# A change to a kernel

A Trainium2 kernel in raw Bass. Each change is traced through the code before it is run; then its result is given, and at the end why.

## The inputs

From the reference program:

~~~python
D_MODEL = 1024
BATCH = 1
SEQ = 512
DEPTH = 2
N_BRANCHES = 4
BRANCH_WIDTH = D_MODEL // 4
HEAD_DIM = 64
N_HEADS = BRANCH_WIDTH // HEAD_DIM
HGRN_CHUNK = 64
IDX_HEADS = 8
IDX_DIM = 32
TOPK_MAX = 256
Q_BLOCK = 128
ROPE_THETA = 10000.0
RWKV_W_LORA = 32
RWKV_A_LORA = 32
RWKV_V_LORA = 32
RWKV_G_LORA = 64
RWKV_COLS = 3 * BRANCH_WIDTH + RWKV_W_LORA + RWKV_A_LORA + RWKV_G_LORA
D_FF = 4 * D_MODEL
NORM_EPS = 1e-6
RWKV_GN_EPS = 64e-5
MASK_VALUE = -1e30
COL_SIZES = (
    BRANCH_WIDTH, BRANCH_WIDTH, BRANCH_WIDTH, BRANCH_WIDTH,
    BRANCH_WIDTH, BRANCH_WIDTH, BRANCH_WIDTH,
    IDX_HEADS * IDX_DIM, IDX_DIM, IDX_HEADS,
    RWKV_COLS,
    BRANCH_WIDTH, BRANCH_WIDTH, BRANCH_WIDTH, N_HEADS,
    N_BRANCHES * D_MODEL,
)
IN_COLS = sum(COL_SIZES)
kernel_name = 'hybrid_gated_hgrn2_dsa_rwkv7_fox'
F32 = jnp.float32
_drawn_inputs = setup_inputs
def setup_inputs(seed: int = 0) -> dict:
    key = jax.random.key(seed)
    ks = jax.random.split(key, 32)
    W = BRANCH_WIDTH
    def nrm(k, shape, scale):
        return scale * jax.random.normal(k, shape, F32)
    def gain(k, n):
        return 1.0 + nrm(k, (DEPTH, n), 0.02)
    return {
        'x': nrm(ks[0], (BATCH, SEQ, D_MODEL), 1.0),
        'norm_mix_pre': gain(ks[1], D_MODEL),
        'norm_mix_post': gain(ks[2], D_MODEL),
        'norm_mlp_pre': gain(ks[3], D_MODEL),
        'norm_mlp_post': gain(ks[4], D_MODEL),
        'w_in': nrm(ks[5], (DEPTH, D_MODEL, IN_COLS), D_MODEL ** -0.5),
        'w_branch': nrm(ks[6], (DEPTH, N_BRANCHES, W, D_MODEL), W ** -0.5),
        'w_out': nrm(ks[7], (DEPTH, D_MODEL, D_MODEL), D_MODEL ** -0.5),
        'hgrn_lb_logits': nrm(ks[8], (DEPTH, W), 1.0),
        'hgrn_norm_w': gain(ks[9], HEAD_DIM),
        'fox_f_bias': 2.0 + nrm(ks[10], (DEPTH, N_HEADS), 0.5),
        'rwkv_mu': jax.random.uniform(ks[11], (DEPTH, RWKV_COLS), F32),
        'rwkv_w0': -3.0 + nrm(ks[12], (DEPTH, W), 1.0),
        'rwkv_w2': nrm(ks[13], (DEPTH, RWKV_W_LORA, W), 0.5 * RWKV_W_LORA ** -0.5),
        'rwkv_a0': nrm(ks[14], (DEPTH, W), 0.5),
        'rwkv_a2': nrm(ks[15], (DEPTH, RWKV_A_LORA, W), RWKV_A_LORA ** -0.5),
        'rwkv_g2': nrm(ks[16], (DEPTH, RWKV_G_LORA, W), RWKV_G_LORA ** -0.5),
        'rwkv_k_k': 0.85 + nrm(ks[17], (DEPTH, W), 0.05),
        'rwkv_k_a': 1.0 + nrm(ks[18], (DEPTH, W), 0.05),
        'rwkv_r_k': nrm(ks[19], (DEPTH, N_HEADS, HEAD_DIM), 0.1),
        'rwkv_ln_w': gain(ks[20], W),
        'rwkv_ln_b': nrm(ks[21], (DEPTH, W), 0.02),
        'rwkv_v0': nrm(ks[22], (DEPTH - 1, W), 0.5),
        'rwkv_v1': nrm(ks[23], (DEPTH - 1, W, RWKV_V_LORA), W ** -0.5),
        'rwkv_v2': nrm(ks[24], (DEPTH - 1, RWKV_V_LORA, W), RWKV_V_LORA ** -0.5),
        'w_up': nrm(ks[25], (DEPTH, D_MODEL, D_FF), D_MODEL ** -0.5),
        'w_down': nrm(ks[26], (DEPTH, D_FF, D_MODEL), D_FF ** -0.5),
    }
def setup_inputs(seed=0):
    import zlib
    import numpy as np
    out = dict(_drawn_inputs(seed))
    spreads = {}
    factors = {'norm_mlp_pre': 2.72,
     'norm_mlp_post': 2.907,
     'hgrn_norm_w': 13.517,
     'rwkv_ln_w': 19.107,
     'rwkv_ln_b': 18.539,
     'norm_mix_post': 2.749,
     'fox_f_bias': 5.521,
     'rwkv_r_k': 4.058}
    for name, (base, spread) in spreads.items():
        noise = np.random.default_rng([zlib.crc32(name.encode()), seed]).standard_normal(out[name].shape)
        drawn = base * np.exp(spread * noise) if base else spread * noise
        out[name] = jnp.asarray(drawn.astype(out[name].dtype))
    for name, factor in factors.items():
        out[name] = (out[name] * factor).astype(out[name].dtype)
    return out
~~~

## The kernel

This version passes the check below. Parts that the changes do not touch are left out, as marked.

~~~python
import numpy as np
import concourse.bass as bass
from concourse import mybir
from contextlib import ExitStack
LAYERS, T, D = 2, 512, 1024
P = 128
KT = D // P
W = D // 4
HD = 64
H = W // HD
NT = T // P
FT = W // P
IH, IDIM, TOPK = 8, 32, min(256, T // 4)
# ... lines 14 to 19 left out
HT = T // 2
HALF = [slice(n * HT, (n + 1) * HT) for n in range(2)]
# ... lines 22 to 26 left out
SM_IK, SM_F, SM_IW = 0, 32, 64
# ... lines 28 to 78 left out
    at = 0
    def place(key, steps, limit):
        nonlocal at
        at = max(at, min(at + steps, END[INDEX[limit]]))
# ... lines 83 to 86 left out
        at = max(at, end)
# ... lines 88 to 150 left out
CC, _n = {}, 0
for name, n in (("ones", P), ("eps", 1), ("ident", P), ("blk", P), ("roth", P), ("roti", P), ("rep", P), ("reprot", P),
                ("cneg", P), ("slt", P), ("sle", P), ("sgt", P), ("sel", H), ("seg", T)):
    CC[name] = _n
# ... lines 155 to 158 left out
def constants():
# ... lines 160 to 176 left out
    sel = np.zeros((P, H))
# ... lines 178 to 194 left out
class Signal:
    def __init__(self, handle, name, per_layer):
        self.handle, self.name, self.per_layer, self.count = handle, name, per_layer, 0
    def at(self, layer, k):
        return self.handle, layer * self.per_layer + k
    def up(self, times=1):
        self.count += times
        return self.handle, 1
def trunk_kernel(nc, x_in, wproj, wmerge, wrest, par_in, con_in, mask_in, rope_in, out):
# ... lines 204 to 206 left out
    MUL, ADD, SUB = ALU.mult, ALU.add, ALU.subtract
    ctx = ExitStack()
    with ctx:
        def sb(name, shape, dt=f32):
            return ctx.enter_context(nc.sbuf_tensor(name, shape, dt))
        signals = []
        def signal(name, per_layer):
            signals.append(Signal(ctx.enter_context(nc.semaphore(name)), name, per_layer))
            return signals[-1]
        x = sb("x", [P, KT, T])
        hn = [sb(f"hn_{n}", [P, KT, T], f32r) for n in ("hi", "lo")]
        y = [sb(f"y_{n}", [P, 2, FT, T], f32r) for n in ("hi", "lo")]
        whi = sb("w_hi", [P, SLOTS, CH], f32r)
        wlo0 = nc.sbuf_base
        wraw = sb("w_raw", [P, SLOTS, CH])
        assert nc.sbuf_base == wlo0 + SLOTS * CH * 4
        wlo = nc.alloc_sbuf_tensor_at("w_lo", [P, SLOTS, CH], f32r, offset=wlo0)
# ... lines 224 to 228 left out
        slab0 = nc.sbuf_base
        slab = sb("slab", [P, 20, FT * T])
        assert nc.sbuf_base == slab0 + 20 * FT * T * 4
        wx = [nc.alloc_sbuf_tensor_at(f"wx_{n}", [P, 2, CH], dt, offset=slab0 + i * FT * T * 4)
# ... lines 233 to 242 stand in the diff
        rstd = sb("rstd", [P, T])
        small = sb("small", [P, T])
        iw = sb("iw", [P, NT, IH])
        st = sb("st", [P, FT, HD])
        lb = sb("lb", [P, 2, FT])
        col = sb("col", [P, 8, 8])
        rstd_t = sb("rstd_t", [P, NT])
        npre = sb("next_pre", [P, KT])
        v1st = sb("v1st", [P, FT, T])
        ps = [ctx.enter_context(nc.psum_tensor(f"bank{i}", [P, 512], f32)) for i in range(8)]
        def S(i, half=None):
            v = slab[:, i, :].rearrange("p (t n) -> p t n", t=FT)
            return v if half is None else v[:, half, :]
        def C(name, lo=0, hi=P, n=P):
            return con[lo:hi, CC[name]:CC[name] + n]
        def pcol(name, i=0, lo=0, hi=P):
            return par[lo:hi, PC[name] + i:PC[name] + i + 1]
        def gain_col(name, m):
            return npre[:, m:m + 1] if name == "npre" else pcol(name, m)
        def heads(ap):
            return ap.rearrange("p (h t) -> p h t", h=H)
        def over_heads(ap):
            return ap[:, None, :].to_broadcast([P, H, P])
# ... lines 266 to 269 left out
        def level_half(side, k, n, half):
            m = (side * len(LEVELS) + k) * P
            v = halves(msk[:, m:m + P], n, half)
            return v[:, None, :, :].to_broadcast([P, H, P // (2 * n), n])
        def level(side, k):
            m = (side * len(LEVELS) + k) * P
# ... lines 276 to 282 left out
        v2w = par[0:32, NPAR + 320:NPAR + 576]
        once = ctx.enter_context(nc.semaphore("tables_loaded"))
        ones_loaded = ctx.enter_context(nc.semaphore("ones_loaded"))
        par_first = ctx.enter_context(nc.semaphore("params_first_loaded"))
# ... lines 287 to 292 stand in the diff
        rope_in_ = signal("rope_loaded", 16)
        w_arrived = [ctx.enter_context(nc.semaphore(f"weights_arrived_{s}")) for s in range(SLOTS + 2)]
        par_loaded = signal("params_loaded", 32)
        x_tiles = signal("x_updated", 4 * KT)
        dense_done = signal("dense_done", UNITS)
        w_hi_done = signal("weights_hi_ready", CHUNKS)
        w_split = signal("weights_split", CHUNKS)
        act_took = signal("act_took_dense", ACT0)
# ... lines 301 to 307 stand in the diff
        o_sq = signal("out_squared", KT + 4)
        d_sq = signal("down_squared", KT + 4)
        out_half = signal("out_first_half_done", 4)
        down_half = signal("down_first_half_done", 4)
        down_half_took = signal("down_first_half_added", 4)
        sumsq = signal("sum_of_squares", 6)
# ... lines 314 to 319 stand in the diff
        h_hi = signal("h_hi_ready", 4 * KT)
        h_ready = signal("h_ready", 4 * KT)
        h_raw = signal("h_normalized_raw", KT)
        h_norm_hi = signal("h_normalized_hi", KT)
# ... lines 324 to 356 left out
        at_lg = signal("logits_ready", 32)
# ... lines 358 to 366 left out
        d_c = signal("d_cumulated", 1)
        d_bc = signal("d_cumulated_broadcast", H)
# ... lines 369 to 420 left out
        def _(sp):
# ... lines 422 to 427 left out
            def load_x(i):
                n, k0, k1 = X_PARTS[i]
                sp.dma_start(x[:, k0:k1, HALF[n]], x_rows[:, k0:k1, HALF[n]]).then_inc(x_loaded[i], 16)
# ... lines 431 to 441 left out
            sp.dma_start(con[:, NHEAD:NCON], con_in[:, NHEAD:NCON]).then_inc(once, 16)
# ... lines 443 to 473 left out
            for i in range(4):
                n, k0, k1 = i // 2, i % 2 * 4, i % 2 * 4 + 4
                sp.wait_ge(x_tiles.handle, LAYERS * 4 * KT + n * KT + k1)
                sp.dma_start(out_rows[:, k0:k1, HALF[n]], x[:, k0:k1, HALF[n]]).then_inc(stored, 16)
            sp.wait_ge(stored, 64)
        @block.tensor
        def _(pe):
            pe.wait_ge(ones_loaded, 16)
            pe.wait_ge(cleared, 1)
            mm = pe.matmul
            with pe.Fori(0, LAYERS) as L:
# ... lines 485 to 534 left out
                def enter():
                    for n in range(2):
                        for pair in range(2):
                            if n == 0:
                                pe.wait_ge(*w_split.at(L, 2 * pair + 2))
                            for k in range(KT):
                                if pair == 0:
                                    pe.wait_ge(*h_ready.at(L, n * KT + k + 1))
                                for d in (2 * pair, 2 * pair + 1):
                                    ins = product3(bank(d)[:, HALF[n]], weights(d, k), [v[:, k, HALF[n]] for v in u], k == 0, k == KT - 1)
                                    if n == 1 and k == KT - 1:
                                        ins.then_inc(*dense_done.up())
                                if (n, pair, k) == (1, 1, 3):
                                    pe.wait_ge(*entry_added.at(L, 1))
                                    mm(ps[5][:, :], C("ones"), xsq[:, 0, :]).then_inc(*sumsq.up())
                    step[0] = END[3]
                def half_sum(b, n, first, last, *terms):
                    for k, term in enumerate(terms):
                        ins = mm(ps[b][:, HALF[n]], C("ones"), term[:, HALF[n]], start=first and k == 0, stop=last and k == len(terms) - 1)
                    if last:
                        ins.then_inc(*sumsq.up())
                def attention(which, q, k, v, pt):
                    base = 16 * which
                    def logits(p):
# ... lines 559 to 563 left out
                        for side in range(2):
                            lo = side * HD
                            ins = mm(ps[4 + side][:, 0:n], q[lo:lo + HD, t, b * P:(b + 1) * P], k[lo:lo + HD, t, 0:n],
                                     start=True, stop=last)
                            if last:
# ... lines 569 to 575 stand in the diff
                            pe.wait_ge(*at_pt.at(L, base + i))
                        for j in range(i // H + 1):
                            ins = pe.transpose(ps[6][:, j * P:(j + 1) * P], S(6 + i % 4 // 2, i % 2)[:, j * P:(j + 1) * P],
                                               C("ident"))
                        ins.then_inc(*at_tr.up())
                    def outputs(p):
# ... lines 582 to 586 left out
                        for j in range(b + 1):
                            for side in range(2):
                                i, h = 2 * p + side, 2 * t + side
                                ins = mm(ps[7][side * HD:(side + 1) * HD, o0:o0 + P], v[:, j, h * HD:(h + 1) * HD],
# ... lines 591 to 612 left out
                def lora_out(i_, b):
                    lo = i_ // FT * 32
# ... lines 615 to 627 left out
                for lv in range(8):
                    dense(("a_level", lv))
                    pe.wait_ge(*a_ops.at(L, lv + 1))
                    for pair in (0, 2):
                        if lv:
                            pe.wait_ge(*a_sc_used.at(L, (lv - 1) * NT + pair + 2))
                        for i in range(4):
                            c, t = pair + i // 2, i % 2
                            cs = slice(c * P, (c + 1) * P)
                            for b in (pair, pair + 1):
                                lo = (b % 2) * HD
# ... lines 639 to 659 left out
                v_ = slab[:, 4, :].rearrange("p (c n) -> p c n", c=NT)
                kh_ = slab[:, 7, :].rearrange("p (c n) -> p c n", c=NT)
                pe.wait_ge(*act_took.at(L, TAKEN_BY["act"][INDEX[("ai", 1)]]))
                for c in range(NT):
# ... lines 664 to 667 left out
                    for t in range(FT):
                        for h in (2 * t, 2 * t + 1):
                            lo = (h % 2) * HD
# ... lines 671 to 676 left out
                    for h in range(H):
                        lo, t = (h % 2) * HD, h // 2
# ... lines 679 to 684 left out
                for t in range(FT):
                    mm(ps[4 + t][:, :], C("blk"), S(19, t), start=True, stop=True).then_inc(*a_ss.up())
# ... lines 687 to 693 left out
                for r, (src, t, con_name) in enumerate(((8, 0, "roth"), (8, 1, "roth"), (9, 0, "roth"), (9, 1, "roth"),
# ... lines 695 to 697 left out
                    mm(ps[4 + r % 2][:, :], C(con_name), S(src, t), start=True, stop=True).then_inc(*b_rot.up())
                    dense(("b_rope", r))
                mm(ps[6][:, :], C("rep", 0, IDIM), small[0:IDIM, :], start=True, stop=True).then_inc(*b_rep.up())
                pe.wait_ge(*b_rope.at(L, 5))
                mm(ps[4][:, :], C("reprot", 0, IDIM), small[0:IDIM, :], start=True, stop=True).then_inc(*b_rot.up())
# ... lines 703 to 706 left out
                for b in range(1, NT):
                    for t in range(2):
                        if n_ix:
                            pe.wait_ge(*b_relu.at(L, n_ix))
                        for j in range(4):
                            lo = j * IDIM
                            mm(ps[4 + j][:, 0:(b + 1) * P], S(11)[lo:lo + IDIM, t, b * P:(b + 1) * P],
                               S(0, 1)[lo:lo + IDIM, 0:(b + 1) * P], start=True, stop=True).then_inc(*b_ix.up())
# ... lines 715 to 737 left out
                for t in range(FT):
                    pe.wait_ge(*c_sq.at(L, t + 1))
                    mm(ps[4 + t][:, :], C("blk"), S(5, t), start=True, stop=True).then_inc(*c_ss.up())
                dense(("c_prep", 0))
                for t in range(FT):
                    pe.wait_ge(*c_vgs.at(L, 2))
                    pe.wait_ge(*c_bsq.at(L, 1 + t))
                    mm(ps[6 + t][:, :], C("blk"), S(0, t), start=True, stop=True).then_inc(*c_ss.up())
# ... lines 746 to 762 left out
                for c in range(NT):
                    cs = slice(c * P, (c + 1) * P)
                    for i, ops in ((0, ((BB, AA), (KK, AA))), (2, ((BB, RT), (KK, RT))), (4, ((AA, BB),))):
# ... lines 766 to 771 left out
                        for m, (a_, b_) in enumerate(ops):
                            for t in range(FT):
                                for side in range(2):
                                    lo = side * HD
# ... lines 776 to 809 left out
                    for t in range(FT):
                        for side in range(2):
                            lo = side * HD
# ... lines 813 to 830 left out
                    def pair(t):
                        for side in range(2):
                            h = 2 * t + side
                            yield slice(side * HD, side * HD + HD), slice(h * HD, (h + 1) * HD), slice(h * P, (h + 1) * P)
                    for t in range(FT):
                        ts_ = slice(t * P, (t + 1) * P)
                        for ls, hs, hp in pair(t):
                            mm(ps[6][ls, ts_], st[ls, t, :], RT[ls, t, cs], start=True, stop=False)
                        for ls, hs, hp in pair(t):
                            mm(ps[6][ls, ts_], U_[:, hs], RBm[:, hp], start=False, stop=False)
                        for ls, hs, hp in pair(t):
                            ins = mm(ps[6][ls, ts_], tm[2][:, c, hs], RKm[:, hp], start=False, stop=True)
                    ins.then_inc(*c_y.up())
                    for t in range(FT):
                        ts_ = slice(t * HD, (t + 1) * HD)
                        for ls, hs, hp in pair(t):
                            mm(ps[7][ls, ts_], tm[1][:, c, hs], U_[:, hs], start=True, stop=False)
                        for ls, hs, hp in pair(t):
                            ins = mm(ps[7][ls, ts_], tm[0][:, c, hs], tm[2][:, c, hs], start=False, stop=True)
# ... lines 850 to 853 left out
                for t in range(FT):
                    mm(ps[4 + t][:, :], C("blk"), S(3, t), start=True, stop=True).then_inc(*c_mean.up())
                dense(("c_norm", 0))
                for t in range(FT):
# ... lines 858 to 860 left out
                    mm(ps[6 + t][:, :], C("blk"), S(5, t), start=True, stop=True).then_inc(*c_var.up())
                dense(("c_norm", 1))
                for t in range(FT):
                    pe.wait_ge(*c_cen.at(L, 1))
                    mm(ps[4 + t][:, :], lora[64:128, t * P:(t + 1) * P], S(15, 0)[64:128, :], start=True, stop=True)\
                        .then_inc(*c_g.up())
# ... lines 867 to 876 stand in the diff
                attention(1, S(10), S(11), slab[:, 12, :].rearrange("p (c n) -> p c n", c=NT), 8)
                dense("branches")
                outs = INDEX[("out", 0)]
                o0 = CHUNK_OF[outs]
# ... lines 881 to 896 left out
                        ins = out_rows_of(m, k)
                    ins.then_inc(*dense_done.up())
                for n in range(2):
# ... lines 900 to 923 stand in the diff
                def ready(q, b, j):
                    pe.wait_ge(*w_split.at(L, q * 16 + (MLP_CHUNK0 + 16 * b + j + 1)))
                    pe.wait_ge(*dve_took.at(L, q * 16 + (DVE0 + 16 * b + j - 3)))
                def units(q, b, times, j0, j1):
                    for j in range(j0, j1):
                        ready(q, b, j)
                        for k in range(KT):
                            if j == 8:
                                pe.wait_ge(*u_ready.at(L, q * 8 + (8 * b + k + 1)))
                            ins = unit(q, b, j, k, hn if j < 8 else u)
                        ins.then_inc(*dense_done.up(times))
                for n in range(2):
                    for pair in range(2):
                        if n == 0:
                            pe.wait_ge(*w_split.at(L, MLP_CHUNK0 + 2 * pair + 2))
                        for k in range(KT):
                            if pair == 0:
                                pe.wait_ge(*h_ready.at(L, (2 + n) * KT + k + 1))
                            for j in (2 * pair, 2 * pair + 1):
                                ins = unit(0, 0, j, k, hn, HALF[n])
                                if n == 1 and k == KT - 1:
                                    ins.then_inc(*dense_done.up())
                            if (n, pair, k) == (0, 0, 2):
                                pe.wait_ge(*o_sq.at(L, 12))
                                half_sum(0, 1, False, True, tmp[:, 2, :], tmp[:, 3, :])
# ... lines 949 to 954 left out
                mm(ps[1][:, :], C("ones"), xsq[:, 0, :]).then_inc(*sumsq.up())
                units(0, last, 1, 11, 12)
                for n in range(2):
# ... lines 958 to 980 stand in the diff
        def _(act):
            fn = act.activation
            def link(ins, sig=act_step):
                ins.then_inc(*sig.up())
                act.wait_ge(*sig.at(L, sig.count))
            act.dma_start(par[:, 0:NPAR], par_in[0:1, :, 0:NPAR].rearrange("a p n -> (a p) n")).then_inc(par_first, 16)
            act.dma_start(con[:, 0:NHEAD], con_in[:, 0:NHEAD]).then_inc(ones_loaded, 16)
            act.preload_act_table(ACT.Ln)
            act.wait_ge(par_first, 16)
            def split_x(m, n, hi, gain):
                fn(hi[:, m, HALF[n]], x[:, m, HALF[n]], ACT.Copy, scale=gain_col(gain, m)).then_inc(*h_hi.up())
                return fn(xsq[:, m, HALF[n]], x[:, m, HALF[n]], ACT.Square)
            for n in range(2):
                for m in range(KT):
                    act.wait_ge(x_tiles.handle, n * KT + m + 1)
                    fn(u[0][:, m, HALF[n]], x[:, m, HALF[n]], ACT.Copy, scale=pcol("pre", m)).then_inc(h_hi.handle, 1)
# ... lines 997 to 999 left out
                    fn(xsq[:, m, HALF[n]], x[:, m, HALF[n]], ACT.Square).then_inc(in_sq.handle, 1)
            with act.Fori(0, LAYERS) as L:
# ... lines 1002 to 1068 left out
                def norm_hi(m):
                    act.wait_ge(*h_raw.at(L, m + 1))
                    fn(hn[0][:, m, :], tmp[:, m % 4, :], ACT.Copy).then_inc(*h_norm_hi.up())
                def norm_rstd(total, done, b, cols=slice(0, T), **bias):
                    act.wait_ge(*sumsq.at(L, total))
                    link(fn(rstd[:, cols], ps[b][:, cols], ACT.Ln, scale=1.0 / D, **bias))
                    fn(rstd[:, cols], rstd[:, cols], ACT.Exp, scale=-0.5).then_inc(*rstd_done.up())
# ... lines 1076 to 1238 left out
                X_, XT_, R_ = c_halves[4:7]
                for c in range(NT):
                    take(("c_mask", c, 1))
                    for k_ in range(11):
                        act.wait_ge(*c_xx.at(L, 11 * c + k_ + 1))
                        n = LEVELS[k_ // 2 + 1]
                        tgt, bk, side = (X_, 5, 0) if k_ % 2 == 0 and k_ < 10 else (XT_, 6, 1)
# ... lines 1246 to 1282 left out
                fn(s5, s5, ACT.Ln, bias=C("ones", SM_F, SM_F + H, 1)).then_inc(*d_ln.up())
                take(("d_prep", 0))
                for h in range(H):
                    act.wait_ge(*d_bc.at(L, h + 1))
# ... lines 1287 to 1292 left out
                def out_taken(m, n=None):
                    cols = slice(0, T) if n is None else HALF[n]
                    act.wait_ge(*(out_half.at(L, m - 3) if n == 0 else dense_done.at(L, outs + m + 1)))
                    if n == 0 and m > 4:
                        act.wait_ge(*added.at(L, m - 4))
# ... lines 1298 to 1300 left out
                    fn(tmp[:, m % 4, cols] if m else rstd[:, :], b_, ACT.Square).then_inc(*o_sq.up())
                    if n != 0:
                        fn(mix[:, m, cols], b_, ACT.Copy).then_inc(*act_took.up())
# ... lines 1304 to 1333 left out
                def square(m, n=None):
                    cols = slice(0, T) if n is None else HALF[n]
                    act.wait_ge(*(down_half_took.at(L, m - 3) if n == 0 else dve_took.at(L, DVE0 + 16 * (QUARTERS - 1) + 8 + m + 1)))
                    if n == 0 and m > 4:
                        act.wait_ge(*added.at(L, 3 + m - 4))
                    fn(tmp[:, m % 4, cols] if m else rstd[:, :], acc[:, m, cols], ACT.Square).then_inc(*d_sq.up())
# ... lines 1340 to 1344 left out
                def relu(q, b, j, times):
# ... lines 1346 to 1348 left out
                    fn(tmp[:, j % 4, :], ps[4 + j % 4][:, :], ACT.Relu).then_inc(*relu_done.up(times))
# ... lines 1350 to 1394 left out
        def _(pool):
# ... lines 1396 to 1403 left out
            with pool.Fori(0, LAYERS) as L:
# ... lines 1405 to 1412 left out
                def add_square(squares, j, m):
                    pool.wait_ge(*squares.at(L, m + 1))
                    if m > 1:
                        pool.wait_ge(*added.at(L, 3 * j + m - 1))
                    pool.tensor_tensor(rstd[:, :], rstd[:, :], tmp[:, m % 4, :], ADD).then_inc(*added.up())
                first_out = CHUNK_OF[INDEX[("out", 0)]]
                for c in range(AHEAD + 1, MLP_CHUNK0 + AHEAD + 1):
# ... lines 1420 to 1422 left out
                    for d in range(MLP0):
                        name, m, kind, _ = DENSE[d]
                        if kind == "br" and name != "branch0" and CHUNK_OF[d] == c - AHEAD - ((name, m // 4) == ("branch1", 0)):
                            pool.wait_ge(*product.at(L, TAKEN_BY["dve"][d]))
                            pool.tensor_tensor(acc[:, m, :], acc[:, m, :], tmp[:, m % 4, :], ADD).then_inc(*merged.up())
# ... lines 1428 to 1438 left out
                for j in range(16):
                    if 10 <= j < 13:
                        add_square(d_sq, 1, j - 9)
                    lo_ahead(0, QUARTERS - 1, j, 1)
                    if j < KT - 1:
                        if j:
                            pool.wait_ge(*xsummed.at(L, j))
                        pool.tensor_tensor(xsq[:, 0, :], xsq[:, 0, :], xsq[:, j + 1, :], ADD).then_inc(*xsummed.up())
        @block.vector
        def _(dve):
            tt, ts, stt = dve.tensor_tensor, dve.tensor_scalar, dve.scalar_tensor_tensor
            def link(ins, sig=dve_step):
                ins.then_inc(*sig.up())
                dve.wait_ge(*sig.at(L, sig.count))
            dve.wait_ge(cleared, 1)
            dve.wait_ge(par_first, 16)
            for i, (n, k0, k1) in enumerate(X_PARTS):
                dve.wait_ge(x_loaded[i], 16)
                dve.sem_inc(x_tiles.handle, k1 - k0)
                for m in range(k0, k1):
                    dve.wait_ge(h_hi.handle, n * KT + m + 1)
                    stt(u[1][:, m, HALF[n]], x[:, m, HALF[n]], pcol("pre", m), u[0][:, m, HALF[n]].bitcast(f32), MUL, SUB)\
                        .then_inc(h_ready.handle, 1)
                    for c in {(0, 0): (0,), (0, 7): (2,)}.get((n, m), ()):
                        dve.wait_ge(w_hi_done.handle, c + 1)
                        if c:
# ... lines 1465 to 1470 stand in the diff
            dve.wait_ge(masks_ready, 1)
            with dve.Fori(0, LAYERS) as L:
                def carry_wait():
                    dve.sem_inc(carrier, 1)
                def norm_raw(m):
                    if m >= 4:
                        dve.wait_ge(*h_norm.at(L, m - 3))
                    stt(tmp[:, m % 4, :], x[:, m, :], pcol("pre", m), rstd[:, :], MUL, MUL).then_inc(*h_raw.up())
                def norm_lo(m):
                    dve.wait_ge(*h_norm_hi.at(L, m + 1))
                    tt(hn[1][:, m, :], tmp[:, m % 4, :], hn[0][:, m, :].bitcast(f32), SUB).then_inc(*h_norm.up())
                def residual_enter(done, src, gain, part, split_gain, first, n, between={}):
                    cols = HALF[n]
                    dve.wait_ge(*rstd_done.at(L, done))
                    base = [0] * KT
                    def scale(m):
                        stt(src[:, m, cols], src[:, m, cols], pcol(gain, m), rstd[:, cols], MUL, MUL).then_inc(*dve_step.up())
                        base[m] = dve_step.count
                    def add(m):
                        dve.wait_ge(*dve_step.at(L, base[m]))
                        tt(x[:, m, cols], x[:, m, cols], src[:, m, cols], ADD).then_inc(*x_tiles.up())
                    def lo(m):
                        dve.wait_ge(*h_hi.at(L, first + m + 1))
                        stt(part[1][:, m, cols], x[:, m, cols], gain_col(split_gain, m), part[0][:, m, cols].bitcast(f32), MUL, SUB)\
                            .then_inc(*h_ready.up())
                    for m in range(KT + 2):
                        if m in between:
                            between[m]()
                        if m < KT:
                            scale(m)
                        if 0 < m <= KT:
                            add(m - 1)
                        if m > 1:
                            lo(m - 2)
                def split(src, hi, lo, sig):
                    link(dve.tensor_copy(hi, src))
                    tt(lo, src, hi.bitcast(f32), SUB).then_inc(*sig.up())
# ... lines 1508 to 1598 left out
                for lv in range(8):
                    for c in range(NT):
                        dve.wait_ge(*a_sc.at(L, lv * NT + c + 1))
                        if lv == 0:
                            tt(heads(AT[c]), heads(ps[4 + c][:, :]), over_heads(C("ident")), MUL).then_inc(*a_sc_used.up())
                        else:
                            carry_wait()
                            n_ = LEVELS[lv - 1]
                            dve.copy_predicated(halves(AT[c], n_, 1).rearrange("p (h b) n -> p h b n", h=H),
                                                level_half(0, lv - 1, n_, 1), packed(ps[4 + c][:, 0:256], n_)
                                                .rearrange("p (h b) n -> p h b n", h=H)).then_inc(*a_sc_used.up())
# ... lines 1610 to 1697 left out
                def softmax(which, bias, between=()):
# ... lines 1699 to 1710 left out
                    def masked(i):
# ... lines 1712 to 1714 left out
                        dve.wait_ge(*at_lg.at(L, base + i + 1))
# ... lines 1716 to 1782 left out
                dve.tensor_copy(heads(X_), over_heads(C("ident")))
                dve.tensor_copy(heads(XT_), over_heads(C("ident")))
                link(dve.tensor_copy(heads(PPs[1]), over_heads(C("ident"))))
                for c in range(NT):
# ... lines 1787 to 1806 left out
                    for lv in range(1, 7):
# ... lines 1808 to 1810 left out
                        dve.copy_predicated(halves(PPs[lv % 2], n, 0).rearrange("p (h b) n -> p h b n", h=H),
                                            level_half(1, lv, n, 0), packed(ps[4][:, 0:256], n)
                                            .rearrange("p (h b) n -> p h b n", h=H)).then_inc(*c_ppu.up())
                        link(dve.tensor_copy(heads(PPs[(lv + 1) % 2]), over_heads(C("ident"))))
                        gated(("c_level", c, lv, 1))
                    gated(("c_out", c, 1))
                    if c + 1 < NT:
                        dve.tensor_copy(heads(X_), over_heads(C("ident")))
                        dve.wait_ge(*c_u.at(L, c + 1))
                        dve.tensor_copy(heads(XT_), over_heads(C("ident")))
                    dve.wait_ge(*c_s.at(L, c + 1))
                    for t in range(FT):
                        ins = tt(st[:, t, :], st[:, t, :], ps[7][:, t * HD:(t + 1) * HD], ADD)
# ... lines 1824 to 1829 left out
                for t in range(FT):
                    ins = stt(S(3, t), ps[4 + t][:, :], -1.0 / HD, S(3, t), MUL, ADD)
                link(ins, c_cen)
                dve.wait_ge(*c_var.at(L, 2))
                for t in range(FT):
                    ins = ts(S(5, t), ps[6 + t][:, :], 1.0 / HD, GN_EPS, MUL, ADD)
# ... lines 1836 to 1838 left out
                for t in range(FT):
                    ins = ts(S(3, t), S(3, t), pcol("lnw", t), pcol("lnb", t), MUL, ADD)
                link(ins)
                link(tt(slab[:, 3, :], slab[:, 3, :], slab[:, 0, :], ADD))
# ... lines 1843 to 1848 left out
                split(S(3), y[0][:, 0, :, :], y[1][:, 0, :, :], y_ready)
                f_, t5, c5 = small[SM_F:SM_F + H, :], S(13, 0)[SM_F:SM_F + H, :], S(13, 1)[SM_F:SM_F + H, :]
                link(ts(f_, f_, pcol("foxb", 0, SM_F, SM_F + H), None, ADD))
                stt(t5, f_, -1.0, f_, MUL, ALU.max).then_inc(*d_abs.up())
                link(ts(f_, f_, 0.0, None, ALU.min))
                gated_to(END[INDEX[("branch2", 1)]])
# ... lines 1855 to 1862 stand in the diff
                softmax(1, lambda b, h, n: S(14 + h // 2, h % 2)[:, 0:n])
# ... lines 1864 to 1871 stand in the diff
                    r_ = tmp[:, m % 4, :]
                    dve.wait_ge(*relu_done.at(L, q * KT + (8 * b + m + 1)))
                    tt(r_, ps[4 + m % 4][:, :], r_, MUL).then_inc(*dve_took.up(times))
                    dve.wait_ge(*dve_took.at(L, q * 16 + (DVE0 + 16 * b + m + 1)))
# ... lines 1876 to 1878 left out
                def added_down(q, b, m, times):
                    dve.wait_ge(*dense_done.at(L, q * 16 + (MLP0 + 16 * b + 8 + m + 1)))
                    tt(acc[:, m, :], acc[:, m, :], ps[4 + m % 4][:, :], ADD).then_inc(*dve_took.up(times))
                def added_half(m, n):
                    cols = HALF[n]
                    dve.wait_ge(*(down_half.at(L, m - 3) if n == 0 else dense_done.at(L, MLP0 + 16 * (QUARTERS - 1) + 8 + m + 1)))
                    tt(acc[:, m, cols], acc[:, m, cols], ps[4 + m % 4][:, cols], ADD)\
                        .then_inc(*(down_half_took if n == 0 else dve_took).up())
# ... lines 1887 to 1895 left out
                dve.wait_ge(*sumsq.at(L, 4))
                v_ = xsq[:, 1, :]
                dve.wait_ge(*xsummed.at(L, KT - 1))
# ... lines 1899 to 1908 stand in the diff
def pack_weights(inputs):
    w_in, w_branch = np.asarray(inputs["w_in"]), np.asarray(inputs["w_branch"])
    w_out, w_up, w_down = (np.asarray(inputs[n]) for n in ("w_out", "w_up", "w_down"))
# ... lines 1912 to 1914 left out
    for l in range(LAYERS):
# ... lines 1916 to 1918 left out
        small[:, SM_F:SM_F + H] = wl[:, D_F:D_F + H]
# ... lines 1920 to 1933 left out
def pack_params(inputs):
    par = np.zeros((LAYERS, P, PAR), np.float32)
    a = {k: np.asarray(v) for k, v in inputs.items()}
    for l in range(LAYERS):
# ... lines 1938 to 1941 left out
        for name, key in (("pre", "norm_mix_pre"), ("post", "norm_mix_post"), ("mpre", "norm_mlp_pre"),
# ... lines 1943 to 1958 left out
def kernel(**inputs):
# ... lines 1960 to 1963 left out
    con, msk, rope = constants()
# ... lines 1965 to 1974 left out
~~~

## The check

Each version is built for the chip and then run in the instruction-level simulator with its race detector on. The run must end, and the outputs must be finite and agree with the reference within bounds. A version can fail by a data race, a semaphore race, a deadlock, NaN or inf, wrong values, a read of memory that it has not written, or a refusal by the build. The simulator fills memory that was never written with NaN and refuses most reads of bytes that still belong to an earlier tile.

## Change 1, to the kernel above

~~~diff
--- before.py
+++ after.py
@@ -233,10 +233,13 @@
               for n, dt, i in (("hi", f32r, 4), ("lo", f32r, 6), ("raw", f32, 6))]
         acc = slab[:, 16:20, :].rearrange("p a (t n) -> p (a t) n", n=T)
         mix = slab[:, 0:4, :].rearrange("p a (t n) -> p (a t) n", n=T)
+        cum = [nc.alloc_sbuf_tensor_at(f"cum_{n}", [P, T], f32r, offset=slab0 + (4 * FT + i) * T * 4) for i, n in enumerate(("hi", "lo"))]
         xsq = mix
         u = [nc.alloc_sbuf_tensor_at(f"u_{n}", [P, KT, T], f32r, offset=slab0 + (8 + 4 * i) * FT * T * 4)
              for i, n in enumerate(("hi", "lo"))]
         con = sb("con", [P, NCON])
+        tab_r = sb("tables_r", [P, 2 * P + H], f32r)
+        ident_r, cneg_r, sel_r = tab_r[:, 0:P], tab_r[:, P:2 * P], tab_r[:, 2 * P:2 * P + H]
         msk = sb("msk", [P, 2 * len(LEVELS) * P], u8)
         par = sb("par", [P, PAR])
         tmp = sb("tmp", [P, 4, T])
@@ -287,6 +290,7 @@
         masks_loaded = ctx.enter_context(nc.semaphore("masks_loaded"))
         x_loaded = [ctx.enter_context(nc.semaphore(f"x_loaded_{i}")) for i in range(4)]
         masks_ready = ctx.enter_context(nc.semaphore("masks_ready"))
+        tables_rounded = ctx.enter_context(nc.semaphore("tables_rounded"))
         cleared = ctx.enter_context(nc.semaphore("buffers_cleared"))
         carrier = ctx.enter_context(nc.semaphore("wait_carrier"))
         stored = ctx.enter_context(nc.semaphore("out_stored"))
@@ -301,7 +305,7 @@
         dve_took = signal("dve_took_dense", DVE0 + 16 * QUARTERS)
         relu_done = signal("relu_ready", 8 * QUARTERS)
         hid_hi = signal("hidden_hi_ready", 8 * QUARTERS)
-        dve_step = signal("dve_step", 193)
+        dve_step = signal("dve_step", 202)
         act_step = signal("act_step", 9)
         in_sq = signal("entry_squared", 2 * KT)
         entry_added = signal("entry_squares_added", 1)
@@ -314,6 +318,8 @@
         added = signal("squares_added", 6)
         xsummed = signal("x_squares_added", KT - 1)
         v_ready = signal("eps_term_ready", 1)
+        o_total = signal("out_squares_added", 3)
+        d_total = signal("down_squares_added", 2)
         rstd_done = signal("rstd_by_exp", 5)
         rstd_tr = signal("rstd_transposed", 1)
         rstd_col = signal("rstd_column_ready", 1)
@@ -569,7 +575,7 @@
                                 ins.then_inc(*at_lg.up())
                         if not last:
                             for side in range(2):
-                                mm(ps[4 + side][:, b * P:n], C("ident"), C("cneg"), start=False, stop=True).then_inc(*at_lg.up())
+                                mm(ps[4 + side][:, b * P:n], ident_r, cneg_r, start=False, stop=True).then_inc(*at_lg.up())
                     def transposed(i):
                         pe.wait_ge(*at_p.at(L, base + i + 1))
                         if i:
@@ -867,10 +873,12 @@
                 dense("D")
                 pe.wait_ge(*y_ready.at(L, 2))
                 dense(("d_prep", 0))
+                pe.wait_ge(tables_rounded, 1)
                 pe.wait_ge(*d_c.at(L, 1))
                 for h in range(H):
-                    mm(ps[4 + h][:, :], con[SM_F:SM_F + H, CC["sel"] + h:CC["sel"] + h + 1].to_broadcast([H, P]),
-                       S(13, 1)[SM_F:SM_F + H, :], start=True, stop=True).then_inc(*d_bc.up())
+                    one = sel_r[SM_F:SM_F + H, h:h + 1].to_broadcast([H, P])
+                    mm(ps[4 + h][:, :], one, cum[1][SM_F:SM_F + H, :], start=True, stop=False)
+                    mm(ps[4 + h][:, :], one, cum[0][SM_F:SM_F + H, :], start=False, stop=True).then_inc(*d_bc.up())
                 dense(("d_prep", 1))
                 pe.wait_ge(*d_bcu.at(L, H))
                 pe.wait_ge(*act_took.at(L, TAKEN_BY["act"][INDEX[("dv", 1)]]))
@@ -900,24 +908,19 @@
                     for m in range(4, KT):
                         if n == 0:
                             pe.wait_ge(*w_split.at(L, o0 + m + 1))
+                        else:
+                            pe.wait_ge(*o_sq.at(L, m + 1))
                         for k in range(KT):
                             ins = out_rows_of(m, k, HALF[n])
                         ins.then_inc(*(out_half if n == 0 else dense_done).up())
-                        if (n, m) == (0, 6):
+                        if (n, m) == (1, 4):
                             pe.wait_ge(*act_took.at(L, TAKEN_BY["act"][outs]))
-                            pe.wait_ge(*added.at(L, 3))
-                            pe.wait_ge(*o_sq.at(L, 5))
-                            half_sum(4, 0, True, False, rstd[:, :], tmp[:, 0, :])
-                        elif (n, m) == (0, 7):
-                            pe.wait_ge(*o_sq.at(L, 6))
-                            half_sum(4, 0, False, False, tmp[:, 1, :])
-                        elif (n, m) == (1, 4):
-                            pe.wait_ge(*o_sq.at(L, 8))
-                            half_sum(4, 0, False, True, tmp[:, 2, :], tmp[:, 3, :])
+                            pe.wait_ge(*o_total.at(L, 1))
+                            half_sum(4, 0, True, True, tmp[:, 0, :])
                         elif (n, m) == (1, 7):
                             pe.wait_ge(*act_took.at(L, TAKEN_BY["act"][outs + 4]))
-                            pe.wait_ge(*o_sq.at(L, 10))
-                            half_sum(0, 1, True, False, rstd[:, :], tmp[:, 0, :], tmp[:, 1, :])
+                            pe.wait_ge(*o_total.at(L, 3))
+                            half_sum(0, 1, True, False, tmp[:, 0, :])
                 def unit(q, b, j, k, src, cols=slice(0, T)):
                     return product3(ps[4 + j % 4][:, cols], weights(MLP_CHUNK0 + 16 * b + j, k), [v[:, k, cols] for v in src],
                                     k == 0, k == KT - 1)
@@ -958,23 +961,18 @@
                     for j in range(12, 16):
                         if n == 0:
                             ready(0, last, j)
+                        else:
+                            pe.wait_ge(*down_half_took.at(L, j - 11))
                         for k in range(KT):
                             ins = unit(0, last, j, k, u, HALF[n])
                         ins.then_inc(*(down_half if n == 0 else dense_done).up())
-                        if (n, j) == (0, 14):
-                            pe.wait_ge(*v_ready.at(L, 1))
-                            pe.wait_ge(*added.at(L, 6))
-                            pe.wait_ge(*d_sq.at(L, 5))
-                            half_sum(0, 0, True, False, xsq[:, 1, :], rstd[:, :], tmp[:, 0, :])
-                        elif (n, j) == (0, 15):
-                            pe.wait_ge(*d_sq.at(L, 6))
-                            half_sum(0, 0, False, False, tmp[:, 1, :])
-                        elif (n, j) == (1, 12):
-                            pe.wait_ge(*d_sq.at(L, 8))
-                            half_sum(0, 0, False, True, tmp[:, 2, :], tmp[:, 3, :])
+                        if (n, j) == (1, 12):
+                            pe.wait_ge(*d_total.at(L, 1))
+                            half_sum(0, 0, True, True, xsq[:, 1, :])
                         elif (n, j) == (1, 15):
+                            pe.wait_ge(*d_total.at(L, 2))
                             pe.wait_ge(*d_sq.at(L, 11))
-                            half_sum(4, 1, True, False, xsq[:, 1, :], rstd[:, :], tmp[:, 0, :], tmp[:, 1, :], tmp[:, 2, :])
+                            half_sum(4, 1, True, False, xsq[:, 1, :], tmp[:, 1, :], tmp[:, 2, :])
                             pe.wait_ge(*d_sq.at(L, 12))
                             half_sum(4, 1, False, True, tmp[:, 3, :])
         @block.scalar
@@ -1465,6 +1463,9 @@
                             dve.wait_ge(w_split.handle, c)
                         tt(wchunk(1, SLOT[c]), wload(SLOT[c]), wchunk(0, SLOT[c]).bitcast(f32), SUB).then_inc(w_split.handle, 1)
             dve.wait_ge(once, ONCE)
+            dve.tensor_copy(ident_r, C("ident"))
+            dve.tensor_copy(cneg_r, C("cneg"))
+            dve.tensor_copy(sel_r, C("sel", n=H)).then_inc(tables_rounded, 1)
             dve.wait_ge(masks_loaded, 16)
             NM = 2 * len(LEVELS) * P
             dve.tensor_copy(msk[:, :], slab[:, 16:18, :].rearrange("p a n -> p (a n)")[:, 0:NM]).then_inc(masks_ready, 1)
@@ -1855,8 +1856,8 @@
                 dve.wait_ge(*d_ln.at(L, 1))
                 link(tt(t5, t5, f_, SUB))
                 carry_wait()
-                dve.tensor_tensor_scan(c5, C("ones", SM_F, SM_F + H, P)[:, 0:1].to_broadcast([H, T]), t5, 0.0, MUL, ADD)\
-                    .then_inc(*d_c.up())
+                link(dve.tensor_tensor_scan(c5, C("ones", SM_F, SM_F + H, P)[:, 0:1].to_broadcast([H, T]), t5, 0.0, MUL, ADD))
+                split(c5, *(v[SM_F:SM_F + H, :] for v in cum), d_c)
                 gated(("d_prep", 0))
                 gated(("d_prep", 1))
                 dve.wait_ge(*d_bcu.at(L, H))
@@ -1864,8 +1865,24 @@
                 gated("branches")
                 split_merged(KT - 2)
                 split_merged(KT - 1)
-                for n in range(2):
-                    residual_enter(2 + n, mix, "post", hn, "mpre", (2 + n) * KT, n)
+                def gather(total, n, k, sig):
+                    return tt(total[:, HALF[n]], total[:, HALF[n]], tmp[:, k, HALF[n]], ADD).then_inc(*sig.up())
+                t0 = tmp[:, 0, :]
+                dve.wait_ge(*added.at(L, 3))
+                dve.wait_ge(*o_sq.at(L, 5))
+                link(tt(t0[:, HALF[0]], t0[:, HALF[0]], rstd[:, HALF[0]], ADD))
+                for k in range(1, 4):
+                    dve.wait_ge(*o_sq.at(L, 5 + k))
+                    gather(t0, 0, k, o_total if k == 3 else dve_step)
+                    dve.wait_ge(*(o_total.at(L, 1) if k == 3 else dve_step.at(L, dve_step.count)))
+                dve.wait_ge(*o_sq.at(L, 9))
+                tt(t0[:, HALF[1]], t0[:, HALF[1]], rstd[:, HALF[1]], ADD).then_inc(*o_total.up())
+                def second_half():
+                    dve.wait_ge(*o_sq.at(L, 10))
+                    dve.wait_ge(*o_total.at(L, 2))
+                    gather(t0, 1, 1, o_total)
+                residual_enter(2, mix, "post", hn, "mpre", 2 * KT, 0, {5: second_half})
+                residual_enter(3, mix, "post", hn, "mpre", 3 * KT, 1)
                 dve.wait_ge(*acc0.at(L, 1))
                 carry_wait()
                 def hidden(q, b, m, times):
@@ -1899,10 +1916,20 @@
                 link(ts(v_, ps[1][:, :], 1.0 / D, EPS, MUL, ADD))
                 stt(v_, v_, EPS * D / P, v_, MUL, MUL).then_inc(*v_ready.up())
                 added_down(0, QUARTERS - 1, 3, 1)
-                for m in range(4, KT):
-                    added_half(m, 0)
+                dve.wait_ge(*added.at(L, 6))
+                dve.wait_ge(*v_ready.at(L, 1))
+                link(tt(v_, v_, rstd[:, :], ADD))
+                added_half(4, 0)
+                for k in range(4):
+                    if k < 3:
+                        added_half(5 + k, 0)
+                    dve.wait_ge(*d_sq.at(L, 5 + k))
+                    gather(v_, 0, k, d_total if k == 3 else dve_step)
+                    dve.wait_ge(*(d_total.at(L, 1) if k == 3 else dve_step.at(L, dve_step.count)))
                 added_half(4, 1)
                 added_half(5, 1)
+                dve.wait_ge(*d_sq.at(L, 9))
+                gather(v_, 1, 0, d_total)
                 residual_enter(4, acc, "mpost", u, "npre", 4 * KT, 0, {4: lambda: added_half(6, 1), 6: lambda: added_half(7, 1)})
                 residual_enter(5, acc, "mpost", u, "npre", 5 * KT, 1)
     return signals
~~~

### Trace

1. The hunks in order.
 - Buffers: `cum` hi/lo alias `slab`; new `tab_r` [P, 260] f32r, sliced into `ident_r`, `cneg_r`, `sel_r`.
 - Semaphores: `tables_rounded`; `dve_step` 193 to 202; `o_total` 3 per layer; `d_total` 2 per layer.
 - PE attention: the mask matmul takes f32r tables, into ps[4..5].
 - PE D prep: the broadcast becomes two f32r matmuls per head, into ps[4..7].
 - PE out: new `o_sq` waits at n=1; the sums into ps[4] and ps[0] read DVE totals.
 - PE down: new `down_half_took` waits; the sums into ps[0] and ps[4] read `xsq[:, 1]`.
 - DVE: table copies; scan then `split` into `cum`; totals in `tmp[:, 0]` and in `v_`.

2. `cum` address. The offset is `slab0 + (4 * FT + i) * T * 4` with FT=2, T=512: 16384 and 18432 bytes from slab0. A slab row is 4096 bytes, so these are the halves of slab row 4. Does this hit live D data? The printed D operands are rows 10, 11, 12, 13, 14-15 and 6-9 (probabilities, plain and transposed). `mix` is rows 0-3, `acc` is 16-19. `wx_hi` covers row 4, but it is made from `wx_raw`, which starts at row 6, a row the D attention uses. `v_` in stage A is row 4, and stage A is long over. The use of row 4 in late stage C and the `wx` load waits are left out. No printed line conflicts.

3. `tab_r` writers and readers. DVE copies ident, cneg and sel after `dve.wait_ge(once, ONCE)`; only the third copy increments `tables_rounded`. Which columns lie below NHEAD is left out, so the coverage of ident by `once` cannot be printed here; "ones" and "eps" come first in the table, and ACT loads that head separately. Every partition of all 260 columns is written, through f32r outputs.

4. PE waits on `tables_rounded` only in D prep, while attention 0 runs earlier. Can `ident_r` be read before it is written? In stage A, PE executes `pe.wait_ge(*a_sc_used.at(L, ...))` for lv≥1, and the increments come from DVE instructions inside the DVE loop, issued after the copies. The Trainium skill's PSUM page says the VectorE queue is strict FIFO. The same DVE stream also waits on several intermediate results between. The table copies finished long before those signals, so attention 0 is ordered behind them.

5. Mask matmul. Both operands are f32r, N=128, output ps[4+side][:, b*P:n], start=False. The columns were written by the preceding q·k matmul with start=True, so their written bits are set and the value adds. Identity is exact in f32r; −8e30 rounded stays a huge negative number.

6. D prep. `link(scan)` then `split(c5, cum_hi, cum_lo, d_c)`: copy with a link, then subtraction incrementing `d_c` once. PE waits `d_c` 1, then for each of 4 heads issues lo with start=True, stop=False and hi with start=False, stop=True, one `d_bc` per head: H=4 as declared. All operands sit on partitions 32..35, K=4, M=128. The sum hi+lo restores c5 to about the split's precision. The WAR on `cum` in the next layer passes through `d_bc` and the whole layer.

7. `dve_step` count. Added: scan link 1, split link 1, first out link 1, out gathers k=1,2 two, `link(tt(v_...))` 1, down gathers k=0,1,2 three. The sum is 9, and 193+9=202. `o_total`: k=3, the half-1 add, `second_half`: 3. `d_total`: k=3 and the half-1 gather: 2. All agree.

8. Out, first half. ACT squares m=0..3 give `o_sq` 1..4 (m=0 in rstd), halves m=4..7 n=0 give 5..8 in tmp 0..3. `added` 3 means rstd holds m=0..3. DVE: t0 half 0 += rstd after `o_sq` 5; then tmp1, tmp2, tmp3 at 6, 7, 8, each with a wait on its predecessor. Total = m 0..7. PE at (1,4) waits `o_total` 1, then one complete group into ps[4] half 0. The old waits `added` 3 and `o_sq` 5..8 all live on through DVE.

9. Out, second half. DVE adds rstd half 1 at `o_sq` 9 (`o_total` 2), then tmp1 at `o_sq` 10 and `o_total` 2 (`o_total` 3). PE at (1,7) sums tmp0 half 1, and the MLP entry adds tmp2, tmp3 after `o_sq` 12. Contents: 0..3, 4, 5, 6, 7, each once. ACT rewrites rstd half 0 only after `sumsq` 2, which follows DVE's half-0 read; half 1 only after `sumsq` 3, which follows `o_total` 3.

10. Is there a cycle? DVE waits `o_sq` 9 before `residual_enter(2)`; it comes from ACT after PE's (1,4) `dense_done`, which PE raises before waiting `o_total` 1. `o_total` 3 stands at m=5 of the residual, behind `rstd_done` 2, which needs `sumsq` from (1,4). `o_sq` 10 needs PE (1,5), not held by `o_total` 3. At that point DVE has issued add(0..3) and lo(0..2); if ACT put its m=5 half after split_x of m≥4, this would lock. ACT's order there is left out, so the printed lines show no cycle.

11. New PE waits. n=1, m=4..7 wait `o_sq` 5..8, raised by n=0 work whose matmuls precede. Down j=12..15 wait `down_half_took` 1..4, raised by `added_half(4..7, 0)`, all issued before DVE waits on any n=1 product. These also keep PE out of a bank another engine still reads.

12. Down totals. DVE waits `added` 6; Pool's third addition needs `d_sq` 4, from ACT after `added_down` 3, which DVE issued already. v_ += rstd is linked. Then `added_half(4,0)`, and k=0: `added_half(5,0)`, `d_sq` 5, tmp0; k=2: `added_half(7,0)`, `d_sq` 7; k=3: `d_sq` 8, `d_total` 1. PE (1,12) waits it after raising `dense_done`, so `added_half(4,1)` runs, ACT gives `d_sq` 9, and the gather makes `d_total` 2. PE (1,15) adds v_, tmp1, tmp2, tmp3: tmp0 and rstd are inside v_. Correct. ps[4] half 1 was consumed by `added_half(4,1)`, implied by `d_sq` 9 and 11.

13. Later writers of v_. `split_x` writes `xsq[:, 1, HALF[0]]` only after x_tiles, behind `rstd_done` 4 and hence the PE read; half 1 likewise behind the last sum. Pool's last read of `xsq[:, 1]` is covered by the wait on `xsummed` 7.

14. Weighing: counts, sums and waits agree. The riskiest new access is PE reading `ident_r`; the `tables_rounded` wait in D prep closes it. What remains open is ACT's unseen order around `second_half` and the unseen tenants of slab row 4. A pass is forecast.

Verdict before the run: it passes the check (chance of passing: 77 in 100).

### Result

The version passed the check. It also gave the right result on a Trainium2 chip.

## Why change 1 passed

A near version failed with a data race:

~~~text
PsumBankConflict: PSUM bank conflict (core 0): DVE READ(bank4) and the earlier PE WRITE(bank4) both use PSUM bank 4, partitions 0-31, and nothing orders them: the earlier instruction is PE instruction #5061 and engine DVE is only synchronized with PE instructions through #4978.
Prior Instruction I-9662 :  PE Matmult out=[dt.float32@bank4_set+256:[[512, 128], [1, 256]]] in=[dt.float32r@u_lo_56_set+1792:[[4096, 128], [1, 256]], dt.float32r@w_hi_set+384:[[4096, 128], [1, 128]]] start_tensor_calc=False stop_tensor_calc=False tile_size=(128, 128) tile_position=(0, 0) 
[cut]
~~~

From that version to this one:

~~~diff
--- before.py
+++ after.py
@@ -306,5 +306,5 @@
         relu_done = signal("relu_ready", 8 * QUARTERS)
         hid_hi = signal("hidden_hi_ready", 8 * QUARTERS)
-        dve_step = signal("dve_step", 201)
+        dve_step = signal("dve_step", 202)
         act_step = signal("act_step", 9)
         in_sq = signal("entry_squared", 2 * KT)
@@ -909,4 +909,6 @@
                         if n == 0:
                             pe.wait_ge(*w_split.at(L, o0 + m + 1))
+                        else:
+                            pe.wait_ge(*o_sq.at(L, m + 1))
                         for k in range(KT):
                             ins = out_rows_of(m, k, HALF[n])
@@ -960,4 +962,6 @@
                         if n == 0:
                             ready(0, last, j)
+                        else:
+                            pe.wait_ge(*down_half_took.at(L, j - 11))
                         for k in range(KT):
                             ins = unit(0, last, j, k, u, HALF[n])
~~~

The easiest break is PSUM reuse. At n=1 PE rewrites the banks whose n=0 halves another engine is still reading. The columns are disjoint, but the Trainium skill's PSUM page puts conflicts per bank and 32-partition quadrant, whatever the columns.

The change removes the early sums that waited on `d_sq` 5 and 6 at (0, 14) and (0, 15), and on `o_sq` 5 and 6 at (0, 6) and (0, 7). Each count follows a read of a half bank, so these waits had ordered the first n=1 matmuls. The sums moved to DVE, and PE's `d_total` or `o_total` wait comes only after the matmuls of (1, 12) or (1, 4).

Two lines wait for these reads: `pe.wait_ge(*down_half_took.at(L, j - 11))`, counts 1 to 4, which restores the order in the down pass, and `pe.wait_ge(*o_sq.at(L, m + 1))`, counts 5 to 8, in the out pass.

The near version lacks both. Its message names a DVE read of bank 4 and a PE write to `bank4_set+256`, 256 columns, from `u_lo`. Likely that is down unit j=12, n=1, against `added_half(4, 0)`: `ps[4 + j % 4]` gives bank 4. No run shows the out pass failing.

The near version also declares `dve_step` as 201; the nine added increments make 202. That error was not the reported failure.

The trace in hindsight. The forecast was right.

Step 11 decided it: `o_sq` 5..8 and `down_half_took` 1..4 "keep PE out of a bank another engine still reads". Step 8 follows the old `o_sq` waits only to the sum; through DVE they reach PE after the matmuls of (1, 4). Step 14 ranked `ident_r` as the riskiest access, while the near version broke on PSUM.

Step 7's nine increments recount: two in D prep, three in out, four in down; 193 + 9 = 202. Steps 2 and 10 rested on left-out lines, the tenants of slab row 4 and ACT's order around `second_half`. The pass shows no fault from either in the run; the chip gave the right result.

To carry over. When a reduction moves from PE to another engine, check which bank reads the removed PE waits also ordered, and find a new wait before PE's next write to each of those banks, even at other columns.
